# A change to a kernel

A Trainium2 kernel in raw Bass. Each change is traced through the code before it is run; then its result is given, and at the end why.

## The inputs

From the reference program:

~~~python
D_MODEL = 1024
BATCH = 1
SEQ = 256
DEPTH = 1
EPS = 1e-6
GRID_W = 64
D_MIX = D_MODEL
GLA_HEADS = 4
GLA_DK = 64
GLA_DV = 128
GLA_KEY_WIDTH = GLA_HEADS * GLA_DK
GLA_WIDTH = GLA_HEADS * GLA_DV
GLA_GATE_RANK = 16
GLA_GATE_NORM = 16.0
GLA_CHUNK = 64
ATT_HEADS = 8
ATT_KV_HEADS = 2
ATT_HEAD_DIM = 64
ATT_WIDTH = ATT_HEADS * ATT_HEAD_DIM
ATT_KV_WIDTH = ATT_KV_HEADS * ATT_HEAD_DIM
Q_BLOCK = 128
ROPE_THETA = 10000.0
N_GROUPS = 8
EXPERTS_PER_GROUP = 8
N_EXPERTS = N_GROUPS * EXPERTS_PER_GROUP
TOP_K = 2
D_EXPERT = 512
MOE_BLOCK = 128
IN_SIZES = (GLA_KEY_WIDTH, GLA_KEY_WIDTH, GLA_WIDTH, GLA_WIDTH,
            GLA_GATE_RANK, GLA_GATE_RANK,
            ATT_WIDTH, ATT_KV_WIDTH, ATT_KV_WIDTH)
D_IN = 2336
N_MEM = 256
NORM_EPS = 1e-6
NEG_INF = -1e30
MIX_WIDTH = D_MODEL
MOBA_WIDTH = MIX_WIDTH // 2
RET_WIDTH = MIX_WIDTH - MOBA_WIDTH
MOBA_HEAD_DIM = 64
MOBA_HEADS = MOBA_WIDTH // MOBA_HEAD_DIM
MOBA_BLOCK = 256
MOBA_TOPK = 3
MOBA_Q_BLOCK = 32
def setup_inputs(seed=0):
    out = dict(first_inputs(seed))
    for name, value in second_inputs(seed + 1).items():
        if name != "x":
            out[name + "_2"] = value
    return out
def setup_inputs(seed=0):
    import zlib
    import numpy as np
    out = dict(_drawn_inputs(seed))
    spreads = {}
    factors = {'gla_up_fwd_bias': 2.936,
     'gla_out_gain': 3.78,
     'q_norm_gain': 2.859,
     'k_norm_gain': 2.768,
     'b_group': 4.863,
     'b_expert': 5.897,
     'att_out_gain': 4.025,
     'norm2_gain': 2.816}
    for name, (base, spread) in spreads.items():
        noise = np.random.default_rng([zlib.crc32(name.encode()), seed]).standard_normal(out[name].shape)
        drawn = base * np.exp(spread * noise) if base else spread * noise
        out[name] = __import__('jax').numpy.asarray(drawn.astype(out[name].dtype))
    for name, factor in factors.items():
        out[name] = (out[name] * factor).astype(out[name].dtype)
    return out
~~~

## The kernel

This version passes the check below. Parts that the changes do not touch are left out, as marked.

~~~python
from contextlib import ExitStack
import numpy as np
import concourse.bass as bass
from concourse import mybir
F32 = mybir.dt.float32
I32 = mybir.dt.int32
ALU = mybir.AluOpType
ACT = mybir.ActivationFunctionType
AX = mybir.AxisListType
P = 128
SEQ, D = 256, 1024
TT = SEQ // P
KD = D // P
EPS = 1e-6
GLA_H, GLA_DK, GLA_DV, GLA_CHUNK, GLA_RANK = 4, 64, 128, 64, 16
GATE_NORM = 16.0
GQA_H, GQA_KV, HD = 8, 2, 64
NG, EPG, NE, F_EXP = 8, 8, 64, 512
D_IN = 2336
C_GQ, C_GK, C_GV, C_GG, C_Z, C_AQ, C_AK, C_AV = 0, 256, 512, 1024, 1536, 1568, 2080, 2208
D_IN2 = 3072
# ... lines 22 to 28 stand in the diff
CROSS_H, CROSS_D = 4, 256
D_FF = 2816
KF = D_FF // P
GU_COLS = 256
N_GU = D_FF // GU_COLS
# ... lines 34 to 37 left out
RING, SLOT = 6, 4096
# ... lines 39 to 49 left out
MOE_UNITS = [(part, q) for q in range(BATCH) for part in ("gate", "up", "down")]
assert len(MOE_UNITS) == 2 * RING
def shape_constants():
# ... lines 53 to 56 left out
    half = GLA_CHUNK // 2
# ... lines 58 to 83 left out
    at, n = {}, 0
    for name, a in cols.items():
        at[name] = (n, n + a.shape[1])
# ... lines 87 to 110 left out
def build(nc, t_in, consts, out):
    c1_at, c2_at = consts["c1_at"], consts["c2_at"]
    with ExitStack() as ctx:
# ... lines 114 to 116 left out
        for signal, stages in (
                ("ss", "n1 mm att n2 fin pm om+pc oc+pf of"),
                ("rstd", "n1 mm gqa att n2 fin pm ret om+pc oc+pf of"),
                ("n", "mix mix2 pc cmix pf"),
                ("tp", "n1 mm mix n2 pm mix2 pc cmix pf"),
                ("Ta", "n1 mm mix n2 pm mix2 pc cmix pf"),
                ("Tv", "n1 mm mix n2 pm mix2 pc cmix pf")):
            base = 0
            for group in stages.split():
                names = group.split("+")
# ... lines 127 to 133 stand in the diff
                if (stage, signal) != ("out", "ev0"):
                    counted[f"{stage}_{signal}"] = ("all_" + signal, base, 1)
                    base += n
        for signal in ("sc", "nm", "exp", "ptp", "PT", "pv"):
            for stage, base in (("gqa", 0), ("moba", 8), ("cross", 14)):
                counted[f"{stage}_{signal}"] = ("attention_" + signal, base, 1)
        for signal, name in (("gs_mm", "sc"), ("gs_tp", "ptp"), ("gs_act", "exp"), ("gs_dve", "PT")):
            counted[signal] = ("attention_" + name, 22, 1)
        for signal, base in (("gu_mm", 0), ("down_mm", 4), ("down_fin", 8)):
            counted[signal] = ("ffn_mm", base, 1)
        def gs_at(stage, i):
            last = GU_SEVEN - 1
            if stage in ("p1", "silu11", "p7", "p5", "silu384"):
                return at("gs_act", 5 * i + 1 + ("p1", "silu11", "p7", "p5", "silu384").index(stage))
# ... lines 148 to 150 left out
        for signal in ("moe_g", "moe_gu", "moe_d"):
            counted[signal] = (signal, 1, 1)
        def S(name):
            name = counted.get(name, (name,))[0]
            if name not in sems:
                sems[name] = ctx.enter_context(nc.semaphore(name))
            return sems[name]
        def at(name, value):
            _, base, stride = counted.get(name, (name, 0, 1))
            return S(name), base + stride * value
        ring = sb("ring", RING * SLOT)
        x = sb("x", TT * D).rearrange("p (t d) -> p t d", t=TT)
        xn = sb("xn", TT * D).rearrange("p (t d) -> p t d", t=TT)
        xT_ = sb("xT", KD * SEQ)
        xT = xT_.rearrange("p (k s) -> p k s", k=KD)
        mix_ = sb("mix", TT * D)
        mix = mix_.rearrange("p (t d) -> p t d", t=TT)
        big = sb("big", 6144)
        aux = sb("aux", 8192)
# ... lines 170 to 184 left out
        bank = [ctx.enter_context(nc.psum_tensor(f"bank{i}", [P, 512], F32)) for i in range(8)]
# ... lines 186 to 252 left out
        proj2 = big[:, :].rearrange("p (t c) -> p t c", t=TT)
        xn_flat = xn[:, :, :].rearrange("p t d -> p (t d)")
        c_kT = aux[:, 4096:6144].rearrange("p (k s) -> p k s", k=KD)
# ... lines 256 to 266 left out
        in2_scale = stat[:, 112:114]
        mem_junk = aux[:, 1024:3072].rearrange("p (t d) -> p t d", t=TT)
        memT = c2[:, :].rearrange("p (k s) -> p k s", k=KD)
        post_scratch = slot(POST_SCRATCH)
# ... lines 271 to 283 left out
        y = mix
        c_qT = big[:, 0:2048].rearrange("p (k s) -> p k s", k=KD)
        ffT = big[:, 0:KF * SEQ].rearrange("p (k s) -> p k s", k=KF)
        down_T = 2 * [aux[:, 3072:6144], aux[:, 0:3072]] + [aux[:, 3072:6144], aux[:, 6144:7680]]
        down_S = [post_scratch[:, 1024 * n:1024 * (n + 1)] for n in range(4)] + [c2[:, 0:1024], c2[:, 1024:1536]]
        down_p1 = c2[:, 1536:2048]
        down_V, down_Q, down_R = row_gain[:, 1, 0:512], row_gain[:, 1, 512:1024], big[:, 5632:6144]
        y_gained = post_scratch[:, 0:D]
# ... lines 292 to 294 left out
        x_rows = t_in["x"][0].rearrange("(t p) d -> p t d", p=P)
        mem_rows = t_in["mem_2"][0].rearrange("(t p) d -> p t d", p=P)
        out_rows = out[0].rearrange("(t p) d -> p t d", p=P)
        def chunks(w):
            return w.rearrange("(k p) c -> p k c", p=P)
        slot_read = {0: ("in_mm", 2), 1: ("in_mm", 4), 2: ("in_mm", 6), 3: ("in_mm", 8), 4: ("in_mm", 10),
# ... lines 301 to 310 stand in the diff
            cols_unit(t_in["w_cq_2"][0], 512 * u, "cq_mm", 2 * u + 2)
        for u in range(2):
            cols_unit(t_in["w_co_2"][0], 512 * u, "co_mm", TT + u + 1)
        for u in range(N_GU):
            w = t_in["w_gate_up_2"][0]
# ... lines 316 to 319 left out
        for n, kn in enumerate(DOWN_UNITS):
            post.append((chunks(t_in["w_down_2"][0])[:, 4 * n:4 * n + kn, :],
                         lambda s, m=kn: s[:, 0:m * D].rearrange("p (k c) -> p k c", k=m), "down_mm", n + 1))
        def gate_up_parts(i):
            w = post_slot(12 + GU_FIRST + i).rearrange("p (j k w n c) -> p j k w n c", j=2, k=4, w=2, n=2)
# ... lines 325 to 328 left out
        def gate_up_buffers(i):
            b = (xn_flat[:, 0:1536], aux[:, 6144:7680])[i % 2]
            return ([b[:, SEQ * m:SEQ * (m + 1)] for m in range(3)], b[:, 768:1536].rearrange("p (m w c) -> p m w c", m=3, w=2),
                    xn_flat[:, 1536 + P * (i % 2):1536 + P * (i % 2 + 1)])
        gs_T = [aux[:, 0:3072], aux[:, 3072:6144]]
# ... lines 334 to 339 stand in the diff
            sums = [down_T[n][:, 512 * h * i:512 * h * (i + 1)].rearrange("p (k c) -> p k c", k=h) for i in range(3)]
            rows = [down_S[n][:, P * h * i:P * h * (i + 1)].rearrange("p (k s) -> p k s", k=h) for i in range(4)]
            act_rows = [[ffT[:, 4 * n + h * j:4 * n + h * (j + 1), t * P:(t + 1) * P] for j in range(2)] for t in range(TT)]
            return w, sums, rows, act_rows
        def product_bank(name, u, t):
            return 2 + u - 2 * t if name == "co" else (2 * u + t) % 4
        def post_slot(u):
            return slot(POST_SLOTS[u % POST_RING])
        def post_wait(eng, u):
            eng.wait_ge(*at(f"w2_in{u % POST_RING}", 32 * (u // POST_RING + 1)))
        block = ctx.enter_context(nc.Block())
        @block.sync
        def _(sp):
            for t in range(TT):
                sp.dma_start(x[:, t, :], x_rows[:, t, :]).then_inc(S(f"x_in{t}"), 16)
            for g, (c, n) in enumerate(IN_UNITS):
                src = chunks(t_in["w_in"][0])[:, :, c:c + n]
# ... lines 357 to 367 left out
            def moe_load(u, expert):
                part, _ = MOE_UNITS[u]
                w = t_in["w_" + part][0, expert].rearrange("e (p k) c -> p (e k c)", p=P)
                sp.dma_start(slot(PRE_UNITS + u), w).then_inc(S(f"moe_in{u % RING}"), 16)
            def moe_slot_free(u, done):
                part, q = MOE_UNITS[u - RING]
                n = done + q + 1 if u >= RING else done - BATCH + q + 1
                sp.wait_ge(*at({"gate": "moe_g", "up": "moe_gu", "down": "moe_d"}[part], n))
# ... lines 376 to 378 left out
            def resident(dst, k, n, c, signal):
                sp.dma_start(dst.rearrange("p (k c) -> p k c", k=n), rows[:, k:k + n, c:c + D]).then_inc(S(signal), 16)
# ... lines 381 to 422 left out
            for u, (src, view, signal, value) in enumerate(post):
                if u < POST_RING:
                    part, q = MOE_UNITS[RING + (POST_SLOTS[u] - G2) % RING]
                    sp.wait_ge(S("moe_d" if part == "down" else "moe_gu"), rounds * NE + (q + 2 - BATCH))
# ... lines 427 to 441 left out
        def _(pool):
# ... lines 443 to 458 left out
            def rstd(name, n, width, col, ready):
                pool.wait_ge(*at(f"{name}_ss", ready))
                pool.tensor_scalar(stat[:, col:col + n], stat[:, col:col + n], 1.0 / width, EPS, ALU.mult,
                                   ALU.add).then_inc(S("pool_chain"), 1)
# ... lines 463 to 477 left out
                rstd_tile("mm", t, 36)
# ... lines 479 to 503 left out
                rstd_tile("fin", t, 6)
# ... lines 505 to 507 left out
            for t in range(TT):
                rstd_tile("pm", t, 38)
                pool.wait_ge(*at("pm_rstd", t + 1))
                pool.tensor_tensor(in2_scale[:, t:t + 1], stat[:, 38 + t:39 + t], stat[:, 6 + t:7 + t], ALU.mult
                                   ).then_inc(S("in2_scale"), 1)
            pool.wait_ge(*at("x_final", TT))
# ... lines 514 to 526 left out
        def _(pe):
# ... lines 528 to 548 left out
            def linear(name, T, lhsT, u, w, n=512):
                for t in range(TT):
                    if u == 0:
                        wait_T(T, t)
# ... lines 553 to 685 left out
            for t in range(TT):
                pe.wait_ge(*at(f"in_ev{t}", 3))
                wait_T("mm", t)
# ... lines 689 to 770 left out
            def gla_out(t):
# ... lines 772 to 774 left out
                for r in range(2):
# ... lines 776 to 782 left out
                    for di, ch in parts:
                        cc = 64 * (ch % 2)
                        n = ch - 1 if di == 0 else 2 - ch
                        for odd in range(2):
                            o = 64 * odd
                            i = pe.matmul(bank[6 + odd][cc:cc + 64, r * P:(r + 1) * P],
                                          decay_exp[o:o + 64, 2 * di + r, t, 1, cc:cc + 64],
                                          state[o:o + 64, 2 * di + r, n, :], start=False, stop=True,
                                          skip_group_check=True)
# ... lines 792 to 813 left out
            wait_T("mix", 0)
# ... lines 815 to 820 left out
            wait_T("mix", 1)
# ... lines 822 to 860 left out
            with pe.Fori(0, rounds) as c, pe.Fori(0, NB) as b:
# ... lines 862 to 865 left out
                def hidden(part, q, dst, signal):
# ... lines 867 to 875 left out
                    i.then_inc(S(signal), 1)
# ... lines 877 to 924 left out
                for n in range(4):
                    t, half = n // 2, n % 2
                    if n < 2:
                        pe.wait_ge(*at("moe_y_a", it * (2 * BATCH) + 2 * BATCH - 1 + half))
                        pe.wait_ge(*at("moe_y_v", it * (2 * BATCH) + 2 * BATCH - 1 + half))
                    pe.matmul(bank[n][:, :], sel_gateT[:, t * P:(t + 1) * P],
                              y_batch[:, half * 512:(half + 1) * 512], start=True, stop=True
                              ).then_inc(S("moe_cmb"), 1)
            def unit_of(g):
                return post_slot(g).rearrange("p (k c) -> p k c", k=KD)
            def post_linear(name, T, lhsT, u, g):
                post_wait(pe, g)
                linear(name, T, lhsT, u, unit_of(g))
            def out_linear(name, T, g, next_T, second_T):
                for t in range(TT):
                    wait_T(T, t)
                    for u in range(2):
                        if t == 0:
                            post_wait(pe, g + u)
                        product(name, xT, u, t, unit_of(g + u),
                                third={(0, 0): second_T, (1, 1): lambda: transposes(next_T, xn, 0)}.get((t, u)))
            for t in range(TT):
# ... lines 947 to 955 stand in the diff
                        else:
                            pe.wait_ge(*at(f"in2_ev{t}", u))
                        for k in range(KD):
                            i = pe.matmul(bank[t][:, :], xT[:, k, t * P:(t + 1) * P], w[:, k, :], start=(k == 0),
                                          stop=(k == KD - 1))
                            if k == KD - 1:
                                i.then_inc(S("in2_mm"), 1)
                            yield
            in2_steps = in2_products()
# ... lines 965 to 982 stand in the diff
                    for t in range(TT):
                        i = pe.transpose(bank[2 + 2 * w + r // 2][:, (r % 2) * SEQ + t * P:(r % 2) * SEQ + (t + 1) * P],
                                         proj2[:, t, c0 + r * P:c0 + (r + 1) * P], ident)
                    if r % 2 == 1:
                        i.then_inc(S("m_tp"), 1)
            project2(6)
# ... lines 989 to 1001 left out
            def moba_turn(n):
                pe.wait_ge(*at("moba_exp", n + 1))
# ... lines 1004 to 1008 left out
            def moba_values(n):
# ... lines 1010 to 1016 left out
                for j, h in enumerate(heads):
                    for k in range(t + 1):
                        i = pe.matmul(bank[5][:, h * HD:(h + 1) * HD], m_probsT[:, ((t + 1) * j + k) * P:((t + 1) * j + k + 1) * P],
                                      proj2[:, k, C_MV + h * HD:C_MV + (h + 1) * HD], start=(k == 0), stop=(k == t))
# ... lines 1021 to 1033 left out
            pe.wait_ge(*at("m_T", 4))
            for n in range(8):
                if n < 6 and n % 2 == 0:
                    moba_scores(n)
                if n >= 2:
# ... lines 1039 to 1045 stand in the diff
                        for r in range(2):
                            for t in range(TT):
                                i = pe.transpose(bank[6 + w][:, r * SEQ + t * P:r * SEQ + (t + 1) * P],
                                                 proj2[:, t, c0 + r * P:c0 + (r + 1) * P], ident)
                        i.then_inc(S("r_tp"), 1)
                if n >= 6:
                    ret_scores(n - 6)
            project2(4)
# ... lines 1054 to 1056 left out
            for t in range(TT):
                for h in range(RET_H):
                    for k in range(t + 1):
                        c = t * P if k == 0 else SEQ
                        i = pe.matmul(bank[6 + t][:, h * P:(h + 1) * P], r_scores[:, h, c:c + P],
                                      proj2[:, k, C_RV + h * P:C_RV + (h + 1) * P], start=(k == 0), stop=(k == t))
# ... lines 1063 to 1066 left out
            for t in range(TT):
                pe.wait_ge(*at(f"in2_ev{t}", 6))
                wait_T("mix2", t)
                for u in range(2):
                    if t == 0:
                        post_wait(pe, 6 + u)
# ... lines 1073 to 1077 left out
            for t in range(TT):
                wait_T("pc", t)
                for u in range(2):
                    if t == 0:
                        post_wait(pe, 8 + u)
                    linear_T("cq", 8 + u, xT, 2 * u, slice(t * P, (t + 1) * P),
                             (lambda: transposes("pc", xn, 1)) if (t, u) == (0, 1) else None, out2_gone if t == 0 else None)
            pe.wait_ge(*at("ck_ev", 4))
# ... lines 1086 to 1101 left out
            for j in range(4):
                if j % 2 == 0:
                    post_wait(pe, 12 + j // 2)
# ... lines 1105 to 1120 left out
            def gate_up_products(i):
                (b11, b12, b21, b22), (t1, t2, t4) = gate_up_parts(i)
                s1, s2, s3, s4 = gs_S
                def block_product(m, left, right, first):
                    for k in range(4):
                        j = pe.matmul(gate_up_bank(i, m), left[:, k, :], right[:, k, :, :], start=(first and k == 0), stop=(k == 3),
                                      skip_group_check=not first)
                    j.then_inc(S("gs_mm"), 1)
                post_wait(pe, 12 + GU_FIRST + i)
# ... lines 1130 to 1134 left out
                pe.wait_ge(*gs_at("p1", i))
# ... lines 1136 to 1143 left out
                pe.wait_ge(*gs_at("p7", i))
                block_product(2, gs_x[1][1], t4, False)
                pe.wait_ge(*gs_at("p5", i))
# ... lines 1147 to 1149 left out
            def down_product(n, name):
                w, (t1, t2, t4), (s1, s2, s3, s4), a = down_parts(n)
                left, right = {"P1": (a[0][0], w[:, 0, :, 0, :]), "P2": (a[0][1], w[:, 1, :, 0, :]), "P3": (s4, w[:, 1, :, 1, :]),
# ... lines 1153 to 1158 left out
            for n in range(4):
                post_wait(pe, G_DOWN + n)
# ... lines 1161 to 1169 left out
            for n in (4, 5):
                post_wait(pe, G_DOWN + n)
# ... lines 1172 to 1176 left out
        def _(act):
            A = nc.scalar.activation
            act_chain = [0]
            def link(i):
                i.then_inc(S("act_chain"), 1)
                act_chain[0] += 1
                act.wait_ge(*at("act_chain", act_chain[0]))
            def squares(name, src, col, junk, ready):
                for t in range(TT):
                    ready(t)
                    square(name, src, col, junk, t)
            def square(name, src, col, junk, t):
                A(junk[:, t, :], src[:, t, :], ACT.Square, accum_out=stat[:, col + t:col + t + 1]
                  ).then_inc(S(f"{name}_ss"), 1)
            def evac_T(name, gain=None, dst=xT, tiles=range(TT), b0=(4, 6)):
                for t in tiles:
# ... lines 1193 to 1196 left out
                    else:
                        for k in range(4):
                            i = A(dst[:, k, t * P:(t + 1) * P], src[:, k * P:(k + 1) * P], ACT.Copy,
                                  scale=col_gain[:, gain, k:k + 1])
# ... lines 1201 to 1220 left out
            squares("n1", x, 0, mix, lambda t: act.wait_ge(*at(f"x_in{t}", 16)))
# ... lines 1222 to 1225 left out
            def in_evac(u):
                c, n = IN_UNITS[u]
                act.wait_ge(*at("in_mm", 2 * u + 1))
                A(proj[:, 0, c:c + n], bank[0][:, 0:n], ACT.Copy, scale=stat[:, 0:1]).then_inc(S("in_ev0"), 1)
            in_evac(0)
            squares("mm", mem, 36, mem_junk, lambda t: act.wait_ge(*at(f"mem_in{t}", 16)))
# ... lines 1232 to 1248 left out
            for i4 in range(4):
# ... lines 1250 to 1252 left out
                A(key_exp[:, i4, :, :], b.rearrange("p (t w c) -> p t w c", t=TT, w=2)[:, :, 0, :], ACT.Exp,
                  scale=-1.0 / GATE_NORM).then_inc(S("sum_exp"), 1)
            for di in range(2):
                act.wait_ge(*at("rest_mm", di + 1))
                A(key_rest[:, di, :, :].rearrange("p t c -> p (t c)"), bank[6 + di][:, :], ACT.Exp,
                  scale=1.0 / GATE_NORM).then_inc(S("rest_exp"), 1)
# ... lines 1259 to 1262 left out
            for r in range(2):
                A(gqa_qT[:, 2 * r:2 * r + 2, :].rearrange("p r s -> p (r s)"), bank[2 + r][:, :], ACT.Copy,
                  scale=HD ** -0.5).then_inc(S("gqa_T"), 1)
# ... lines 1266 to 1297 left out
            evac_T("mix", tiles=(0,), b0=(2, 4))
            silu_gate(1)
            att_squares(1)
            evac_T("mix", tiles=(1,), b0=(2, 4))
            for t in range(TT):
# ... lines 1303 to 1306 left out
                A(xn[:, t, :].rearrange("p (k q) -> p q k", k=KD), x[:, t, :].rearrange("p (q k) -> p q k", k=KD), ACT.Copy,
                  scale=stat[:, 4 + t:5 + t]).then_inc(S("n2_n"), 1)
# ... lines 1309 to 1321 left out
            with act.Fori(0, rounds) as c, act.Fori(0, NB) as b:
                it = c * NB + b
                act.wait_ge(*at("moe_selT_tp", it + 1))
                A(sel_gateT, bank[5][:, 0:SEQ], ACT.Copy).then_inc(S("moe_selT"), 1)
                for q in range(BATCH):
# ... lines 1327 to 1329 left out
                    if q == 2:
                        act.wait_ge(*at("cvw_in", 48))
                        act.wait_ge(*at("ckw_in", 96))
                        for home, kept in homes:
                            A(kept, home, ACT.Copy)
# ... lines 1335 to 1340 left out
                    for m in (0, 2):
                        A(y_batch[TOK * q:TOK * (q + 1), SEQ * m:SEQ * (m + 1)],
                          bank[6 + q % 2][TOK * m:TOK * (m + 1), 0:SEQ], ACT.Copy).then_inc(S("moe_y_a"), 1)
                    if q == BATCH - 1:
                        for home, kept in homes:
                            i = A(home, kept, ACT.Copy)
# ... lines 1347 to 1353 stand in the diff
                    act.wait_ge(*at(f"{name}_mm", 2 * u + 1))
# ... lines 1355 to 1365 stand in the diff
                t, heads = MOBA_GROUPS[n]
                w = (t + 1) * P
                for j, h in enumerate(heads):
                    c = MOBA_H * t + h
# ... lines 1370 to 1389 stand in the diff
            A(two_chunks(r_qT, 0), bank[6][:, :], ACT.Copy).then_inc(S("r_T"), 1)
            in2_evac(5)
            for t in range(TT):
                act.wait_ge(*at("ret_o", t + 1))
                A(r_square[:, t, :], bank[6 + t][:, :], ACT.Square).then_inc(S("ret_sq"), 1)
                A(ret_o[:, t, :], bank[6 + t][:, :], ACT.Copy).then_inc(S("ret_oc"), 1)
            act.wait_ge(*at("rope", 2))
            def gate(t):
                act.wait_ge(*at(f"in2_ev{t}", 6))
                A(ret_g[:, t, :], proj2[:, t, C_RG:C_RG + 512], ACT.Silu).then_inc(S("rg_silu"), 1)
# ... lines 1400 to 1403 left out
            def y_half(name, t):
                for u in range(2):
                    act.wait_ge(*at(f"{name}_mm", 2 * u + t + 1 if name == "down" else 2 * t + u + 1))
                    A(y[:, t, 512 * u:512 * (u + 1)], bank_y(name, u, t)[:, :], ACT.Copy).then_inc(S(f"{name}_ev{t}"), 1)
# ... lines 1408 to 1431 left out
            def gate_up_turned(i):
                j = 2 * (GU_FIRST + i)
                act.wait_ge(*at("gs_tp", i + 1))
                A(ffT[:, j:j + 2, :].rearrange("p k s -> p (k s)"), bank[7][:, :], ACT.Copy).then_inc(S("ff_h"), 2)
            act.wait_ge(*at("ff_h", 4))
            for i in range(GU_SEVEN):
# ... lines 1438 to 1441 left out
                A(p1, gate_up_bank(i, 0), ACT.Copy).then_inc(S("gs_act"), 1)
# ... lines 1443 to 1447 left out
                A(p7, gate_up_bank(i, 2), ACT.Copy).then_inc(S("gs_act"), 1)
# ... lines 1449 to 1451 left out
                A(p5, gate_up_bank(i, 3), ACT.Copy).then_inc(S("gs_act"), 1)
# ... lines 1453 to 1455 left out
            A(down_p1, DOWN_BANK["P1"][:, :], ACT.Copy).then_inc(S("down_p1"), 1)
# ... lines 1457 to 1459 left out
        def _(dve):
            V = nc.vector
            dve_chain = [0]
            V.memset(xn[:, 0, 0:P], 0.0).then_inc(S("clock_in"), 1)
            def link(i):
                i.then_inc(S("dve_chain"), 1)
                dve_chain[0] += 1
                dve.wait_ge(*at("dve_chain", dve_chain[0]))
            def scaled(name, src, col, gain=None, dst=xn, signal=None, tiles=range(TT)):
                for t in tiles:
# ... lines 1470 to 1475 left out
                    i.then_inc(S(signal or f"{name}_n"), 1)
# ... lines 1477 to 1537 left out
            for t in range(TT):
                dve.wait_ge(*at("gate_ln", t + 1))
                V.scalar_tensor_tensor(la[:, t, :], bank[6 + t][:, :], 0.0, gate_tmp[:, 0, t, :], ALU.min,
                                       ALU.subtract).then_inc(S("la"), 1)
# ... lines 1542 to 1605 left out
            def gla_squares_sum(t):
                dve.wait_ge(*at("gla_sq", 2 * (t + 1)))
                V.tensor_reduce(stat[:, 8 + 4 * t:12 + 4 * t], gate_tmp[:, 1, t, :].rearrange("p (h d) -> p h d", h=GLA_H),
                                AX.X, ALU.add).then_inc(S("gla_ss"), 1)
# ... lines 1610 to 1614 left out
            def mix_tile(t):
# ... lines 1616 to 1618 left out
                V.tensor_tensor(mix[:, t, 0:512], o_gla[:, t, :], gla_sg[:, t, :], ALU.mult).then_inc(S("mix_n"), 1)
# ... lines 1620 to 1662 left out
            evac_T("mix", tiles=(0,), b0=(2, 4))
# ... lines 1664 to 1666 left out
            evac_T("mix", tiles=(1,), b0=(2, 4))
            def add_out(name, t, u):
                xs = x[:, t, 512 * u:512 * (u + 1)]
                dve.wait_ge(*at(f"{name}_mm", 2 * t + u + 1))
                V.tensor_tensor(xs, xs, bank[(2 * u + t) % 4][:, :], ALU.add).then_inc(S(f"{name}_ev{t}"), 1)
# ... lines 1672 to 1714 left out
            V.tensor_tensor(rg[0], lg, over(rs[0], NG), ALU.subtract).then_inc(S("route_d"), 1)
# ... lines 1716 to 1728 left out
            V.tensor_tensor(r8[2], r8[0], over(rs[1], EPG), ALU.subtract).then_inc(S("route_d"), 1)
# ... lines 1730 to 1750 left out
            with dve.Fori(0, rounds) as c:
                with dve.Fori(0, NB) as b:
# ... lines 1753 to 1783 left out
                    for n in range(4):
                        t, half = n // 2, n % 2
                        xs = x[:, t, half * 512:(half + 1) * 512]
                        dve.wait_ge(*at("moe_cmb", it * 4 + n + 1))
                        V.tensor_tensor(xs, xs, bank[n][:, :], ALU.add).then_inc(S("moe_xadd"), 1)
                V.memset(first_round, 0.0)
                V.tensor_scalar(slots_now, slots_now, float(TOK), None, ALU.add).then_inc(S("moe_round"), 1)
# ... lines 1791 to 1794 left out
            def evac_odd(name, n, dst_of, bank_of, scale=None):
                for u in range(n):
                    dve.wait_ge(*at(f"{name}_mm", 2 * u + 2))
                    if scale is None:
                        i = V.tensor_copy(dst_of(u), bank_of(u))
                    else:
                        i = V.tensor_scalar(dst_of(u), bank_of(u), scale, None, ALU.mult)
                    i.then_inc(S(f"{name}_ev1"), 1)
            def two_chunks(dst, j):
                return dst[:, 2 * j:2 * j + 2, :].rearrange("p k s -> p (k s)")
# ... lines 1805 to 1811 stand in the diff
                                ).then_inc(S("in2_ev1"), 1)
            dve.wait_ge(*at("c2_in", 16))
            def rope(c0, nh, hw, name):
                v = proj2[:, :, c0:c0 + nh * HD].rearrange("p t (h d) -> p t h d", d=HD)
# ... lines 1816 to 1819 left out
                for n, (a, b) in enumerate(((lo, cos), (hi, sin), (hi, cos), (lo, sin))):
                    i = V.tensor_tensor(tmp[n], a, b, ALU.mult)
                link(i)
                link(V.tensor_tensor(lo, tmp[0], tmp[1], ALU.subtract))
                V.tensor_tensor(hi, tmp[2], tmp[3], ALU.add).then_inc(S("rope"), 1)
            def moba_max(n):
# ... lines 1826 to 1831 left out
                link(V.tensor_tensor(p, bank[2 + n % 2][:, :].rearrange("p (j s) -> p j s", s=w),
                                     C2("causal", 2 * P - w, 2 * P).unsqueeze(1).to_broadcast([P, len(heads), w]), ALU.add))
# ... lines 1834 to 1840 left out
            def moba_output(t):
                dve.wait_ge(*at("moba_pv", 2 if t == 0 else 6))
                link(V.reciprocal(ersum[:, 8 * t:8 * t + 8], esum[:, 8 * t:8 * t + 8]))
                V.tensor_tensor(mix[:, t, 0:512].rearrange("p (h d) -> p h d", d=HD),
                                bank[5][:, :].rearrange("p (h d) -> p h d", d=HD),
                                ersum[:, 8 * t:8 * t + 8].unsqueeze(2).to_broadcast([P, 8, HD]), ALU.mult
                                ).then_inc(S("moba_o"), 1)
            W = SEQ + P
            def ret_decay(h):
# ... lines 1850 to 1873 stand in the diff
            dve.wait_ge(*at("in2_ev0", 4))
            dve.wait_ge(*at("in2_ev1", 4))
            rope(C_RQ, 2 * RET_H, 32, "ret")
            moba_max(5)
# ... lines 1878 to 1883 left out
            in2_evac(4)
# ... lines 1885 to 1888 left out
            V.tensor_reduce(stat[:, 40:48], r_square[:, :, :].rearrange("p t (h d) -> p (t h) d", h=RET_H), AX.X,
                            ALU.add).then_inc(S("ret_ss"), 1)
# ... lines 1891 to 1895 left out
            for t in range(TT):
# ... lines 1897 to 1900 left out
                V.tensor_tensor(mix[:, t, 512:1024], ret_o[:, t, :], ret_g[:, t, :], ALU.mult).then_inc(S("mix2_n"), 1)
# ... lines 1902 to 1910 left out
            def add_normed(of, col, signal, t, parts=1):
                dve.wait_ge(*at(f"{of}_rstd", t + 1))
                for n in range(parts):
                    c = slice(n * D // parts, (n + 1) * D // parts)
                    V.scalar_tensor_tensor(x[:, t, c], y_gained[:, c], stat[:, col + t:col + t + 1], x[:, t, c],
                                           ALU.mult, ALU.add).then_inc(S(signal), 1)
# ... lines 1917 to 1946 left out
            def down_sums(n):
                w, (t1, t2, t4), _, _ = down_parts(n)
                post_wait(dve, G_DOWN + n)
# ... lines 1950 to 1953 left out
                b11, b12, b21, b22 = w[:, 0, :, 0, :], w[:, 0, :, 1, :], w[:, 1, :, 0, :], w[:, 1, :, 1, :]
# ... lines 1955 to 1957 left out
                V.tensor_tensor(t4, b21, t2, ALU.subtract).then_inc(S("down_T"), 1)
            def gate_up_sums(i, part):
                (b11, b12, b21, b22), (t1, t2, t4) = gate_up_parts(i)
                if part == 0:
                    post_wait(dve, 12 + GU_FIRST + i)
# ... lines 1963 to 1969 left out
                else:
                    V.tensor_tensor(t4, b21, t2, ALU.subtract).then_inc(S("gs_dve"), 1)
# ... lines 1972 to 1974 left out
            s1, s2, s3, s4 = gs_S
# ... lines 1976 to 1989 left out
            for i in range(GU_SEVEN):
# ... lines 1991 to 2000 left out
                dve.wait_ge(*gs_at("p1", i))
# ... lines 2002 to 2009 left out
                dve.wait_ge(*gs_at("p7", i))
                link(V.tensor_tensor(p7, p7, p1, ALU.add))
                dve.wait_ge(*gs_at("p5", i))
# ... lines 2013 to 2018 left out
                V.tensor_tensor(c12, p1, gate_up_bank(i, 3), ALU.add).then_inc(S("gs_dve"), 1)
# ... lines 2020 to 2025 left out
            def down_join(dst, a, b, ready, signal=None):
                dve.wait_ge(*at("down_fin", ready))
                i = V.tensor_tensor(dst, a, b, ALU.add)
                if signal:
                    i.then_inc(S(signal), 1)
# ... lines 2031 to 2051 left out
def kernel(**inputs):
# ... lines 2053 to 2055 left out
    arrays, t_in = {}, {}
# ... lines 2057 to 2060 left out
        t_in[name] = dram(f"in_{name}_dram", np.ascontiguousarray(inputs[name]))
# ... lines 2062 to 2068 left out
~~~

## The check

Each version is built for the chip and then run in the instruction-level simulator with its race detector on. The run must end, and the outputs must be finite and agree with the reference within bounds. A version can fail by a data race, a semaphore race, a deadlock, NaN or inf, wrong values, a read of memory that it has not written, or a refusal by the build. The simulator fills memory that was never written with NaN and refuses most reads of bytes that still belong to an earlier tile.

## Change 1, to the kernel above

~~~diff
--- before.py
+++ after.py
@@ -22,7 +22,8 @@
 C_MQ, C_MK, C_MV, C_RQ, C_RK, C_RV, C_RG = 0, 512, 1024, 1536, 1792, 2048, 2560
 IN2_UNITS = [C_MQ, C_MK, C_MV, C_RQ, C_RV, C_RG]
 MOBA_GROUPS = [(0, (0, 2, 4, 6)), (0, (1, 3, 5, 7)), (1, (0, 2)), (1, (1, 3)), (1, (4, 6)), (1, (5, 7))]
-POST_SLOTS = (2, 3, 4, 5, 0)
+POST_SLOTS = (2, 3, 4, 5)
+IN2_SEVEN = 3
 POST_SCRATCH = 1
 POST_RING = len(POST_SLOTS)
 MOBA_H, RET_H, RET_DK, RET_DV = 8, 4, 64, 128
@@ -127,7 +128,7 @@
                 for i, stage in enumerate(names):
                     counted[f"{stage}_{signal}"] = ("all_" + signal, base + i + 1 - len(names), len(names))
                 base += (1 if group in ("gqa", "ret") else TT) * len(names)
-        for signal, counts in (("mm", (10, 4, 12, 4, 4, 4)), ("ev0", (5, 2, 6, 2, 2, 2)),
+        for signal, counts in (("mm", (10, 4, 6, 4, 4, 4)), ("ev0", (5, 2, 6, 2, 2, 2)),
                                ("ev1", (5, 2, 6, 2, 2, 2))):
             base = 0
             for stage, n in zip("in out in2 out2 cq co".split(), counts):
@@ -301,10 +302,12 @@
                      6: ("out_mm", TT + 1), 7: ("out_mm", TT + 2)}
         G2 = PRE_UNITS + len(MOE_UNITS)
         post = []
+        def in2_mm_at(u, t):
+            return 2 * (u if u == 0 else u - IN2_SEVEN) + t + 1
         def cols_unit(w, c, signal, value):
             post.append((chunks(w)[:, :, c:c + 512], lambda s: s.rearrange("p (k c) -> p k c", k=KD), signal, value))
         for u, c in enumerate(IN2_UNITS):
-            cols_unit(t_in["w_in_2"][0], c, "in2_mm", 2 * u + 2)
+            cols_unit(t_in["w_in_2"][0], c, *(("in2_block", 7 * u) if 1 <= u <= IN2_SEVEN else ("in2_mm", in2_mm_at(u, 1))))
         for u in range(2):
             cols_unit(t_in["w_out_2"][0], 512 * u, "out2_mm", TT + u + 1)
         for u in range(2):
@@ -334,6 +337,19 @@
         spare = c1[:, c1_at["cum_f"][0]:c1_at["cum_f"][0] + 1024]
         gs_S = [v.rearrange("p (k s) -> p k s", k=4) for v in (spare[:, 0:512], spare[:, 512:1024], row_gain[:, 1, 0:512], row_gain[:, 1, 512:1024])]
         gs_x = [[xT[:, 4 * j:4 * j + 4, t * P:(t + 1) * P] for j in range(2)] for t in range(TT)]
+        def quarter(v):
+            return v.rearrange("p (k c) -> p k c", k=4)
+        gate_home = [proj2[:, k // 2, C_RG + 256 * (k % 2):C_RG + 256 * (k % 2 + 1)] for k in range(4)]
+        in2_T = [[quarter(ring[:, 1024 * m:1024 * (m + 1)]) for m in range(3)],
+                 [quarter(ring[:, 3072:4096]), quarter(spare), None]]
+        in2_S = [v.rearrange("p (k s) -> p k s", k=4) for v in (aux[:, 3072:3584], aux[:, 3584:4096], mix[:, 0, 512:1024], mix[:, 1, 512:1024])]
+        in2_bank = [bank[b][:, 0:256] for b in (0, 1, 6, 7)]
+        in2_p1a, in2_p1b, in2_p7, in2_p5 = post_scratch[:, 3584:3840], post_scratch[:, 3840:4096], mix[:, 1, 0:256], mix[:, 1, 256:512]
+        def in2_parts(u):
+            w = post_slot(u).rearrange("p (k c) -> p k c", k=KD)
+            return [w[:, 4 * j:4 * j + 4, 256 * n:256 * (n + 1)] for j in range(2) for n in range(2)], in2_T[(u - 1) % 2]
+        def in2_quarter(t, k):
+            return gate_home[k] if t is None else t[:, k, :]
         def down_parts(n):
             h = DOWN_UNITS[n] // 2
             w = post_slot(G_DOWN + n)[:, 0:2 * h * D].rearrange("p (j k w c) -> p j k w c", j=2, k=h, w=2)
@@ -947,9 +963,36 @@
                 pe.wait_ge(S("moe_xadd"), rounds * (4 * NB) + 2 + 2 * t)
                 transposes("pm", x, t, 4 + 2 * t)
             def in2_products():
+                s1, s2, s3, s4 = in2_S
+                def block_product(m, left, right, first):
+                    for k in range(4):
+                        i = pe.matmul(in2_bank[m], left[:, k, :], right(k), start=(first and k == 0), stop=(k == 3),
+                                      skip_group_check=not first)
+                        if k == 3:
+                            i.then_inc(S("in2_block"), 1)
+                        if k % 2 == 1:
+                            yield
                 for u in range(6):
                     post_wait(pe, u)
                     w = unit_of(u)
+                    if 1 <= u <= IN2_SEVEN:
+                        (b11, b12, b21, b22), T = in2_parts(u)
+                        b11, b12, b21, b22 = ((lambda k, b=b: b[:, k, :]) for b in (b11, b12, b21, b22))
+                        t1, t2, t4 = ((lambda k, b=b: in2_quarter(b, k)) for b in T)
+                        pe.wait_ge(*at("in2_ev0", u))
+                        yield from block_product(0, gs_x[0][0], b11, True)
+                        pe.wait_ge(*at("in2_ev1", u))
+                        pe.wait_ge(*at("in2_T", u))
+                        yield from block_product(1, s2, t2, True)
+                        pe.wait_ge(*at("in2_p", 4 * u - 3))
+                        yield from block_product(0, gs_x[0][1], b21, False)
+                        yield from block_product(2, s3, b12, True)
+                        yield from block_product(3, s1, t1, True)
+                        pe.wait_ge(*at("in2_p", 4 * u - 1))
+                        yield from block_product(2, gs_x[1][1], t4, False)
+                        pe.wait_ge(*at("in2_p", 4 * u))
+                        yield from block_product(3, s4, b22, False)
+                        continue
                     for t in range(TT):
                         if u == 0:
                             wait_T("pm", t)
@@ -965,18 +1008,17 @@
             def project2(n):
                 for _ in range(n):
                     next(in2_steps)
-            project2(16)
+            project2(8)
             pe.wait_ge(S("moe_v_ev"), rounds * NB + 1)
-            for part, steps in enumerate((11, 11)):
-                if part == 1:
-                    pe.wait_ge(*at("ck_ev", 2))
+            for part in range(2):
                 for half in range(2):
                     for j in range(2):
                         for t in range(TT):
-                            i = pe.transpose(bank[6 + half][:, j * SEQ + t * P:j * SEQ + (t + 1) * P],
+                            i = pe.transpose(bank[2 + 2 * part + half][:, j * SEQ + t * P:j * SEQ + (t + 1) * P],
                                              moe_k[:, t, (4 * part + 2 * half + j) * P:(4 * part + 2 * half + j + 1) * P], ident)
                 i.then_inc(S("k_tp"), 1)
-                project2(steps)
+            project2(28)
+            pe.wait_ge(*at("ck_ev", 4))
             pe.wait_ge(*at("rope", 1))
             for w, c0 in enumerate((C_MQ, C_MK)):
                 for r in range(4):
@@ -1039,7 +1081,7 @@
                     moba_values(n - 2)
                 if 1 <= n < 7:
                     moba_turn(n - 1)
-                project2(5)
+                project2(5 if n < 4 else 4)
                 if n == 5:
                     pe.wait_ge(*at("rope", 2))
                     for w, c0 in enumerate((C_RQ, C_RK)):
@@ -1347,7 +1389,7 @@
                         i.then_inc(S("moe_v_ev"), 1)
             for t in range(TT):
                 act.wait_ge(S("moe_xadd"), rounds * (4 * NB) + 2 + 2 * t)
-                square("fin", x, 6, mix, t)
+                square("fin", x, 6, xn, t)
                 evac_T("pm", 1, tiles=(t,))
             def evac_even(name, n, dst_of, bank_of, scale=1.0):
                 for u in range(n):
@@ -1355,11 +1397,13 @@
                     A(dst_of(u), bank_of(u), ACT.Copy, scale=scale).then_inc(S(f"{name}_ev0"), 1)
             def two_chunks(dst, j):
                 return dst[:, 2 * j:2 * j + 2, :].rearrange("p k s -> p (k s)")
-            squares("pm", x, 38, mix, lambda t: act.wait_ge(*at("x_final", t + 1)))
+            squares("pm", x, 38, xn, lambda t: act.wait_ge(*at("x_final", t + 1)))
             def in2_evac(u):
-                act.wait_ge(*at("in2_mm", 2 * u + 1))
+                act.wait_ge(*at("in2_mm", in2_mm_at(u, 0)))
                 if u == 0:
                     act.wait_ge(*at("in2_scale", 1))
+                elif u == IN2_SEVEN + 1:
+                    act.wait_ge(*at("in2_ev0", u))
                 A(proj2[:, 0, IN2_UNITS[u]:IN2_UNITS[u] + 512], bank[0][:, :], ACT.Copy, scale=in2_scale[:, 0:1]).then_inc(S("in2_ev0"), 1)
             def moba_exp(n):
                 act.wait_ge(*at("moba_nm", n + 1))
@@ -1370,20 +1414,44 @@
                     p = m_probs[:, n % 2, j * w:(j + 1) * w]
                     i = A(p, p, ACT.Exp, bias=negmax[:, c:c + 1], accum_out=esum[:, c:c + 1])
                 i.then_inc(S("moba_exp"), 1)
+            def in2_read(u, what):
+                act.wait_ge(*at("in2_block", 7 * (u - 1) + {"p1": 1, "c11": 3, "p7": 4, "p5": 5}[what]))
+                s0, s1 = in2_scale[:, 0:1], in2_scale[:, 1:2]
+                if what == "p1":
+                    act.wait_ge(*at("in2_ev0", u))
+                    act.wait_ge(*at("in2_ev1", u))
+                    A(in2_p1a, in2_bank[0], ACT.Copy, scale=s0)
+                    i = A(in2_p1b, in2_bank[0], ACT.Copy, scale=s1)
+                elif what == "c11":
+                    i = A(proj2[:, 0, IN2_UNITS[u]:IN2_UNITS[u] + 256], in2_bank[0], ACT.Copy, scale=s0)
+                elif what == "p7":
+                    i = A(in2_p7, in2_bank[2], ACT.Copy, scale=s1)
+                else:
+                    i = A(in2_p5, in2_bank[3], ACT.Copy, scale=s1)
+                i.then_inc(S("in2_p"), 1)
             in2_evac(0)
             for n in range(4):
                 act.wait_ge(*at("k_tp", 1 + n // 2))
-                A(c_kT[:, 2 * n:2 * n + 2, :].rearrange("p k s -> p (k s)"), bank[6 + n % 2][:, :], ACT.Copy
+                A(c_kT[:, 2 * n:2 * n + 2, :].rearrange("p k s -> p (k s)"), bank[2 + n][:, :], ACT.Copy
                   ).then_inc(S("ck_ev"), 1)
-            in2_evac(1)
+            act.wait_ge(*at("in2_scale", 2))
+            for what in ("p1", "c11", "p7", "p5"):
+                in2_read(1, what)
+            in2_read(2, "p1")
+            in2_read(2, "c11")
             for r in range(2):
                 act.wait_ge(*at("m_tp", r + 1))
                 A(two_chunks(m_qT, r), bank[2 + r][:, :], ACT.Copy, scale=HD ** -0.5).then_inc(S("m_T"), 1)
-            in2_evac(2)
+            in2_read(2, "p7")
+            in2_read(2, "p5")
             moba_exp(0)
+            in2_read(3, "p1")
             moba_exp(1)
-            in2_evac(3)
-            for n in range(2, 6):
+            in2_read(3, "c11")
+            in2_read(3, "p7")
+            moba_exp(2)
+            in2_read(3, "p5")
+            for n in range(3, 6):
                 moba_exp(n)
             in2_evac(4)
             act.wait_ge(*at("r_tp", 1))
@@ -1805,7 +1873,7 @@
             evac_T("pm", 1)
             scaled("fin", x, 6, row_gain[:, 1, :], x, "x_final")
             def in2_evac(u):
-                dve.wait_ge(*at("in2_mm", 2 * u + 2))
+                dve.wait_ge(*at("in2_mm", in2_mm_at(u, 1)))
                 if u == 0:
                     dve.wait_ge(*at("in2_scale", 2))
                 V.tensor_scalar(proj2[:, 1, IN2_UNITS[u]:IN2_UNITS[u] + 512], bank[1][:, :], in2_scale[:, 1:2], None, ALU.mult
@@ -1850,24 +1918,72 @@
                 dve.wait_ge(*at("ret_sc", h + 1))
                 V.tensor_tensor(r_scores[:, h, :], bank[6 + h % 2][:, 0:W], C2("decay", h * W, (h + 1) * W), ALU.mult
                                 ).then_inc(S("ret_decayed"), 1)
+            def in2_sums(u):
+                (b11, b12, b21, b22), (t1, t2, t4) = in2_parts(u)
+                post_wait(dve, u)
+                if u == 3:
+                    dve.wait_ge(*at("in2_block", 7))
+                link(V.tensor_tensor(t1, b12, b11, ALU.subtract))
+                link(V.tensor_tensor(t2, b22, t1, ALU.subtract))
+                V.tensor_tensor(b12, b22, b12, ALU.subtract)
+                if t4 is None:
+                    t4 = proj2[:, :, C_RG:C_RG + 512].rearrange("p t (k c) -> p t k c", k=2)
+                    b21, t2 = (v.rearrange("p (t k) c -> p t k c", k=2) for v in (b21, t2))
+                V.tensor_tensor(t4, b21, t2, ALU.subtract).then_inc(S("in2_T"), 1)
+            def in2_u2(u):
+                dve.wait_ge(*at("in2_block", 7 * (u - 1) + 2))
+                dve.wait_ge(*at("in2_p", 4 * u - 3))
+                V.scalar_tensor_tensor(in2_p1a, in2_bank[1], in2_scale[:, 0:1], in2_p1a, ALU.mult, ALU.add)
+                link(V.scalar_tensor_tensor(in2_p1b, in2_bank[1], in2_scale[:, 1:2], in2_p1b, ALU.mult, ALU.add))
+            def in2_tile1(u):
+                c = IN2_UNITS[u]
+                dve.wait_ge(*at("in2_p", 4 * u - 1))
+                link(V.tensor_tensor(in2_p7, in2_p7, in2_p1b, ALU.add))
+                dve.wait_ge(*at("in2_p", 4 * u))
+                V.tensor_tensor(proj2[:, 1, c + 256:c + 512], in2_p7, in2_p5, ALU.add)
+                dve.wait_ge(*at("in2_block", 7 * (u - 1) + 6))
+                V.scalar_tensor_tensor(proj2[:, 1, c:c + 256], in2_bank[2], in2_scale[:, 1:2], in2_p1b, ALU.mult, ALU.add
+                                       ).then_inc(S("in2_ev1"), 1)
+            def in2_tile0(u):
+                c = IN2_UNITS[u]
+                dve.wait_ge(*at("in2_block", 7 * u))
+                V.scalar_tensor_tensor(proj2[:, 0, c + 256:c + 512], in2_bank[3], in2_scale[:, 0:1], in2_p1a, ALU.mult, ALU.add
+                                       ).then_inc(S("in2_ev0"), 1)
+            for t in range(TT):
+                dve.wait_ge(*at("pm_Ta", t + 1))
+                dve.wait_ge(*at("pm_Tv", t + 1))
+            s1, s2, s3, s4 = in2_S
+            V.tensor_tensor(s3, gs_x[0][0], gs_x[1][0], ALU.subtract)
+            link(V.tensor_tensor(s1, gs_x[1][0], gs_x[1][1], ALU.add))
+            link(V.tensor_tensor(s2, s1, gs_x[0][0], ALU.subtract))
+            V.tensor_tensor(s4, gs_x[0][1], s2, ALU.subtract)
+            in2_sums(1)
             in2_evac(0)
-            in2_evac(1)
+            in2_u2(1)
+            in2_sums(2)
+            in2_tile1(1)
+            in2_tile0(1)
             dve.wait_ge(*at("in2_ev0", 2))
             dve.wait_ge(*at("in2_ev1", 2))
             rope(C_MQ, 2 * MOBA_H, 8, "moba")
+            in2_u2(2)
+            in2_sums(3)
             for r in range(2):
                 dve.wait_ge(*at("m_tp", 3 + r))
                 V.tensor_copy(two_chunks(m_kT, r), bank[4 + r][:, :]).then_inc(S("m_T"), 1)
+            in2_tile1(2)
             moba_max(0)
-            in2_evac(2)
+            in2_tile0(2)
             moba_max(1)
             moba_PT(0)
+            in2_u2(3)
             moba_max(2)
             moba_PT(1)
             moba_max(3)
+            in2_tile1(3)
             moba_output(0)
+            in2_tile0(3)
             moba_PT(2)
-            in2_evac(3)
             moba_max(4)
             moba_PT(3)
             dve.wait_ge(*at("rope", 1))
~~~

### Trace

1. Hunks in order.
- `POST_SLOTS` goes from five to four (slot 0 leaves the ring); `IN2_SEVEN = 3`.
- The `mm` count of in2 goes from 12 to 6.
- `in2_mm_at` is new; units 1 to 3 release their slots by `("in2_block", 7 * u)`.
- New views: `in2_T` (ring 0:4096, `spare` in c1, gate columns of `proj2`), `in2_S` (aux 3072:4096, two halves of mix), `in2_bank` (banks 0, 1, 6, 7), `in2_p1a/p1b/p7/p5` (post_scratch 3584:4096, mix tile 1).
- PE: seven block products for units 1 to 3.
- PE: key transposes move to banks 2 to 5; step counts change.
- ACT: square junk moves from mix to xn; `in2_read` is added; evacuation order changes.
- DVE: `in2_sums`, `in2_u2`, `in2_tile1` and `in2_tile0` are added and interleaved.

2. Algebra. s3=A11-A21, s1=A21+A22, s2=s1-A11, s4=A12-s2. t1=B12-B11, t2=B22-t1, b12 becomes B22-B12, t4=B21-t2. Bank 0: A11·B11, then +A12·B21, giving C11. Bank 1: P6=s2·t2. Bank 6: P7=s3·(B22-B12), then +A22·t4. Bank 7: P5=s1·t1, then +s4·B22. Write U2=P1+P6. C21=U2+P7+A22·t4, C22=U2+P7+P5 and C12=U2+P5+s4·B22: the Winograd identities. Row scales: tile 0 outputs use s0 throughout, tile 1 outputs s1. The values are right.

3. Do the matmul flags keep partial sums? The second products use `start=(first and k == 0)`, hence False. Nothing else starts a group in banks 0, 1, 6 or 7 between the two halves, and the Trainium skill's PSUM page says `first_mm` clears only its own bank. The bits stay set and the sums add.

4. Counts of `in2_block`: P1 1, P6 2, A12·B21 3, P7 4, P5 5, A22·t4 6, s4·B22 7. ACT waits 1, 3, 4, 5 for p1, c11, p7, p5; DVE waits 2, 6, 7. `in2_p` reaches 4u-3, 4u-2, 4u-1, 4u. PE waits 4u-3 before reopening bank 0, 4u-1 before bank 6, 4u before bank 7. Every reader finishes before its bank is written again.

5. Bank reuse between units. Unit 2 waits `at("in2_ev0", u)` = 2, from `in2_tile0(1)`, which waits block 7, which follows the PE wait for in2_p 4; c11 was then read. Bank 1: in2_ev1 2 follows `in2_u2(1)`. Bank 6 is read by `in2_tile1` before its increment, bank 7 by `in2_tile0`. Unit 4 writes banks 0 and 1 after both counts reach 4. No collision.

6. Could two engines raise `in2_ev0` without order? ACT gives 1; DVE gives 2 to 4, each behind PE waits on the previous count; ACT unit 4 has `elif u == IN2_SEVEN + 1: act.wait_ge(*at("in2_ev0", u))`, so 5 follows 4. `in2_ev1` comes from DVE only.

7. Scratch reuse. p1a and p1b for unit 2 are overwritten after explicit waits on both event counts. p7 is overwritten after block 11; that product follows in2_ev1 2, whose DVE instruction stands after the p7 and p5 readers. T[0] for unit 3 waits `in2_block` 7. T[1] is used by unit 2 alone; its gate part is overwritten only by `in2_evac(5)`, after in2_mm 5, later on the PE queue than unit 2.

8. Same-engine hazards on DVE: t1, t2, s1, s2, p1b and p7 are linked before being read. The p1a write comes before the linked p1b, s3 before the linked s1; the link on the later strict-FIFO instruction covers them. The in-place b12 write comes before the op that raises `in2_T`, and PE uses s2, s3 and b12 only after `in2_T`.

9. Step total. Yields: 16 + 3·14 + 2·16 = 90. Calls: 8+28+6+(4·5+4·4)+4 = 82. Old: 96 yields against 16+22+6+40+4 = 88. Both leave 8, for lines not shown, so the schedule agrees with them.

10. Deadlock, first trips. After step 36 PE has issued block 10, having needed in2_p 5. ACT reaches that after the four key copies (both k_tp already issued) and unit 1; DVE reaches tile0(1) behind ACT's in2_p 1, 3 and 4, which need nothing of unit 2. Then rope 1 and m_tp follow. `project2(6)` issues P7, P5 and A22·t4 of unit 2; in2_p 7 comes after ACT's two m_tp copies, already possible.

11. Deadlock, the loop. n=0: steps 43 and 44 finish unit 2, then in2_ev0 3 needs tile0(2), behind `moba_max(0)`, whose scores are already issued. n=1: in2_p 9 follows moba_exp(0); P7 ends at step 52. n=2: P5, then in2_p 11 after moba_exp(1); step 57 needs in2_p 12, behind moba_exp(2), whose scores were issued at the head of n=2. n=3: step 58 gives block 21; step 59 needs tile0(3), behind `moba_output(0)`, which needs the two value groups at n=2 and n=3, both already issued. `moba_max(3)` stands in that chain; whether `moba_scores(2)` also issues group 3 is unprinted, but the `n % 2 == 0` call implies pairs. No cycle appears.

12. Banks 6 and 7 against retention: the transposes at n=5 wait rope 2, which follows in2_ev0 and in2_ev1 at 4, so units 1 to 3 have left. The moba_turn bank is in lines not shown. Key transposes in banks 2 to 5: the pm evacuation of tile 0 was waited in `project2(8)`; banks 2 and 3 are freed by the moe_xadd wait before pm transposes. m_tp waits `ck_ev` 4.

13. Ring with four slots. Post 4 waits in2_mm 2; 5, 6, 7 wait blocks 7, 14, 21; 8 and 9 wait in2_mm 4 and 6, matching `in2_mm_at`. The DVE in-place write precedes in2_T, which precedes the block. Down unit 4 waits down_mm 1 and unit 5 waits down_mm 2, which PE raises in its first loop. The DVE lookahead there is unprinted. DVE writes slot 0 after pm_Ta and pm_Tv, hence after the last expert products.

14. Is xn free for junk? It carries the n2 rows; ACT writes it after the moe_xadd wait, which depends on the last expert batch. Its next visible use is the pc stage. Mix was junk before, so it held nothing live.

15. Do aux 3072:4096, `spare`, post_scratch 3584:4096 or the gate columns hold something live, such as `moe_k`, rope's `tmp` or `m_probs`? Those definitions lie in lines left out; c_kT begins at 4096 and no printed view overlaps while these are live. Left open.

16. Operands: each scalar_tensor_tensor has one PSUM input; the t4 views are [P,2,2,256] on all three sides, and `gate_home[k]` matches k//2, k%2. Legal.

17. Weighing: no fault appears in the printed lines. The riskiest access is ACT rewriting p1a and p1b while DVE may still read them; `act.wait_ge(*at("in2_ev0", u))` and its in2_ev1 partner close it. What remains is unseen buffer overlap. The forecast is a pass.

Verdict before the run: it passes the check (chance of passing: 77 in 100).

### Result

The version passed the check. It also gave the right result on a Trainium2 chip.

## Why change 1 passed

A near version deadlocked:

~~~text
DeadlockException: Deadlock detected!
simulate(): machine quiescent with 61 timeline(s) still parked — deadlock:
  core 0 I-1993: parked on SemWait { wait: SyncWait { sync_type: semaphore, id: 118, ant_name: Some("all_n"), wait_mode: sem_ge_imm, wait_value: Some(5), wait_reg: None }, receive_overhead_ns: 29 }
  core 0 I-289: parked on SemWait { wait: SyncWait { sync_type: semaphore, id: 108, ant_name: Some("all_mm"), wait_mode: sem_ge_imm, wait_value: Some(29), wait_reg: None }, receive_overhead_ns: 0 }
[cut]
~~~

From that version to this one:

~~~diff
--- before.py
+++ after.py
@@ -129,5 +129,5 @@
                     counted[f"{stage}_{signal}"] = ("all_" + signal, base + i + 1 - len(names), len(names))
                 base += (1 if group in ("gqa", "ret") else TT) * len(names)
-        for signal, counts in (("mm", (10, 4, 12, 4, 4, 4)), ("ev0", (5, 2, 6, 2, 2, 2)),
+        for signal, counts in (("mm", (10, 4, 6, 4, 4, 4)), ("ev0", (5, 2, 6, 2, 2, 2)),
                                ("ev1", (5, 2, 6, 2, 2, 2))):
             base = 0
~~~

`counted` packs the stages' matmul counts onto one semaphore, `all_mm`, so each base is the sum of the counts before it. Units 1 to 3 now raise `in2_block`; only units 0, 4 and 5 still reach `i.then_inc(S("in2_mm"), 1)`, twice each. That is 6, and `("mm", (10, 4, 6, 4, 4, 4))` says 6, so `out2_mm` starts at 10+4+6 = 20. `in2_mm_at` follows the same numbering: `in2_mm_at(5, 1)` is 6.

The near version kept 12, which puts the `out2_mm` base at 26. PE really leaves `all_mm` at 20 after in2 and could raise it to at most 24 with out2's four increments. I-289 waits for `all_mm` 29, that is `out2_mm` 3. This is likely the slot-release wait `"out2_mm", TT + u + 1` with u = 0. An evacuation in the order of `y_half` would stop earlier, at `out2_mm` 1, that is 27. The cq products, which raise `all_mm` next, stand after `wait_T("pc", t)` on the PE queue, and the pc stage is itself stalled, so 29 is never reached. I-1993 waits for `all_n` 5, the first `pc_n` (mix 2 + mix2 2 + 1), which likely stalls downstream of the same missing out2 counts.

The deciding rule comes from the code: a stage's declared count must equal its increments. The message confirms it.

The trace in hindsight. The forecast was right. The fact that decides against the near version is only named in step 1 ("goes from 12 to 6"); no step adds up the base 20 behind it. Step 13 comes closest: posts 8 and 9 wait `in2_mm` 4 and 6, and 6 is the true total. Steps 9 to 11 hold on recount: 90 yields, 82 calls, blocks 10 and 21 where stated.

Step 11 guessed that `moba_scores` issues pairs. Steps 12, 13 and 15 left `moba_turn`, the down lookahead and buffer overlaps to unprinted lines, and step 14 rested on the next visible use of xn. The pass settles these for the simulated run; the separate chip run gave the right result.

To carry over. When a change moves some of a stage's increments to another semaphore, and stages share one semaphore through cumulative bases, recount that stage's remaining increments against its declared count, then check the first wait of the following stage.
